# A change to a kernel

A Trainium2 kernel in raw Bass. Each change is traced through the code before it is run; then its result is given, and at the end why.

## The inputs

From the reference program:

~~~python
D_MODEL = 1024
BATCH = 1
SEQ = 256
DEPTH = 1
GRID_W = 64
CTX_LEN = 256
N_MIXERS = 4
N_MOD = 6
EPS = 1e-6
FFN_HIDDEN = -(-8 * D_MODEL // (3 * 256)) * 256
GLA_HEADS = 4
GLA_QK = D_MODEL // 2
GLA_VD = D_MODEL
GLA_DK = GLA_QK // GLA_HEADS
GLA_DV = GLA_VD // GLA_HEADS
GLA_RANK = 16
GLA_GATE_NORM = 16.0
GLA_CHUNK = 64
GLA_IN = 2 * GLA_QK + GLA_VD + D_MODEL + 2 * GLA_RANK
HY_SHORT = 3
HY_BANDS = 16
HY_EMB = 1 + 2 * HY_BANDS
HY_FILTER_DIM = 64
HY_DECAY_TARGET = 1e-2
HY_FAST_DECAY = 0.3
HY_SLOW_DECAY = 1.5
ML_HEADS = 4
ML_INNER = 2 * D_MODEL
ML_DH = ML_INNER // ML_HEADS
ML_BLOCK = 4
ML_NBLOCKS = ML_INNER // ML_BLOCK
ML_CONV = 3
ML_CHUNK = 64
S5_GROUP = 16
S5_GROUPS = D_MODEL // S5_GROUP
S5_STATE = 64
S5_DT_MIN = 1e-3
S5_DT_MAX = 1e-1
N_GLA = (DEPTH + 3) // N_MIXERS
N_HY = (DEPTH + 2) // N_MIXERS
N_ML = (DEPTH + 1) // N_MIXERS
N_S5 = DEPTH // N_MIXERS
CHUNK = 64
A_HEADS = 8
A_DK = 128
A_DV = 128
A_CONV = 4
A_W = A_HEADS * A_DV
B_HEADS = 16
def setup_inputs(seed=0):
    out = dict(first_inputs(seed))
    for name, value in second_inputs(seed + 1).items():
        if name != "x":
            out[name + "_2"] = value
    return out
def setup_inputs(seed=0):
    import zlib
    import numpy as np
    out = dict(_drawn_inputs(seed))
    spreads = {}
    factors = {'gla_norm_g': 5.529,
     'b_ada_2': 3.086,
     'b_gate_2': 8.0,
     'a_log_2': 5.908,
     'norm_a_2': 8.0,
     'rel_bias_2': 5.005,
     'ln1_b_2': 2.781,
     'b_conv_ffn_2': 7.932,
     'ln2_b_2': 2.849}
    for name, (base, spread) in spreads.items():
        noise = np.random.default_rng([zlib.crc32(name.encode()), seed]).standard_normal(out[name].shape)
        drawn = base * np.exp(spread * noise) if base else spread * noise
        out[name] = jnp.asarray(drawn.astype(out[name].dtype))
    for name, factor in factors.items():
        out[name] = (out[name] * factor).astype(out[name].dtype)
    return out
~~~

## The kernel

This version passes the check below. Parts that the changes do not touch are left out, as marked.

~~~python
from contextlib import ExitStack
import concourse.bass as bass
from concourse import mybir
import numpy as np
F32 = mybir.dt.float32
F32R = mybir.dt.float32r
I32 = mybir.dt.int32
ALU = mybir.AluOpType
ACT = mybir.ActivationFunctionType
AX_X = mybir.AxisListType.X
P = 128
D = 1024
KT = D // P
T = 256
# ... lines 15 to 20 left out
DH, DDK = 8, 128
# ... lines 22 to 63 left out
ADDED = [p for p, name in enumerate(SOLVE) if name in ("T2", "T4", "T8", "W")]
# ... lines 65 to 82 left out
def two_blocks(nc, panels, x, ctx_x, columns, c_rows, w_glr, w_gate, w_beta_a, head_rows, rel_bias, out):
    _, first, stream = plan_stream()
    place = {entry: n for n, entry in enumerate(stream)}
    with ExitStack() as ctx:
        def sb(name, shape, dt=F32, scope=ctx):
            return scope.enter_context(nc.sbuf_tensor(name, shape, dt))
        signals = {}
        def S(name):
            if name not in signals:
                signals[name] = ctx.enter_context(nc.semaphore(name))
            return signals[name]
        PB = ctx.enter_context(nc.psum_tensor("panel_banks", [P, TURNS, 512], F32))
        MB = ctx.enter_context(nc.psum_tensor("work_banks", [P, 4, 512], F32))
        raw = sb("raw", [P, RAW, HALF])
        whi = sb("w_hi", [P, PARTS, HALF], F32R)
        wlo = sb("w_lo", [P, PARTS, HALF], F32R)
        xt = sb("x_t", [P, KT, T])
        cols = sb("columns", [P, NCOL])
        ident = sb("ident", [P, P])
        ones = sb("ones", [P, T])
        twice_diag = sb("twice_diag", [P, P])
        cwide = sb("c_wide", [P, D])
        modc = sb("mod_cols", [P, 48, 2])
        mod2 = sb("mod2_cols", [P, 48])
        cact = sb("c_act", [P, 2, 8])
        sc_a = sb("scale_a", [P, 2, 8])
        gcol = sb("gate_cols", [P, 8])
        rs = sb("rs", [P, 512])
        eps = sb("eps", [P, 4])
        m16t, m16, d32, d64 = (rs[:, n * P:n * P + P] for n in range(4))
        dec = sb("g_decay", [P, 8, 4])
        ends = sb("g_ends", [P, 8])
        above = rs[:, T:T + P]
        below = rs[:, T + P:T + 2 * P]
# ... lines 117 to 123 stand in the diff
            hhi = sb("act_hi", [P, 16, T], F32R, scope)
            hlo = sb("act_lo", [P, 16, T], F32R, scope)
        sb("under_hi", [P, KT, T])
        bq = sb("band_q", [P, KT, T])
        sb("under_lo", [P, KT, T])
        bk = sb("band_k", [P, KT, T])
        def arena(name, size, scope):
            tensor, at = sb(name, [P, size], F32, scope), [0]
            def take(*shape, at_=None):
                n = int(np.prod(shape))
                start = at[0] if at_ is None else at_
                if at_ is None:
                    at[0] += n
                assert start + n <= size, (name, start + n, size)
                names = "abcd"[:len(shape)]
                view = tensor[:, start:start + n]
                if len(shape) > 1:
                    view = view.rearrange(f"p ({' '.join(names)}) -> p {' '.join(names)}",
                                          **{k: v for k, v in zip(names, shape)})
                return view
# ... lines 144 to 146 left out
        with ExitStack() as scope:
# ... lines 148 to 152 left out
            g_x = take(8, 2 * T)
            g_a = take(GH, 4, T, at_=take.at[0] - 4096)
            e_at = take.at[0]
# ... lines 156 to 158 left out
            g_soft = take(8, 2 * T)
            g_k3 = take(8, T, at_=e_at + 4096)
            g_q3 = take(8, T, at_=e_at + 6144)
            s_at = take.at[0]
# ... lines 163 to 170 stand in the diff
            mod_rows = take(8, 256, at_=GH * T)[0:4]
            row_sum = ends[0:4, 0:2]
            h1 = take(KT, 2 * T, at_=s_at)
            g_sq = take(GH, 2, T, at_=e_at + 2048)
            g_rs = take(GH, T, at_=e_at + 4096)
            assert s_at + 4096 <= WORK
        with ExitStack() as scope:
            fhi = sb("hidden_hi", [P, FT, T], F32R, scope)
            cparts = fhi[:, 0, 0:32].rearrange("p (a b) -> p a b", b=4)
            flo = sb("hidden_lo", [P, FT, T], F32R, scope)
# ... lines 181 to 189 left out
        with ExitStack() as scope:
            take = arena("mix_work", WORK, scope)
            m_at = take.at[0]
            qkv = take(24, T)
            zs = take(KT, T)
            kb = take(DH, T)
            eg = take(DH, T)
            vb = take(2, D)
            rs2 = vb.rearrange("p a b -> p (a b)")
            dm = take(DH, 384)
# ... lines 200 to 203 left out
            s_a, s_n, s_nt, s_u = ([take(8, P, at_=t_at + 1024 * n), take(8, P, at_=m_at + at)]
                                   for n, at in enumerate((10240 + 1024, 8192, 8192 + 1024, 10240)))
            a21 = take(8, P, at_=t_at + 4096)
            vn.append(take(D, at_=t_at))
# ... lines 208 to 214 stand in the diff
            bv = take(2, D, at_=m_at + 2048)
            bx = take(BH, T, at_=m_at + 8192)
            bp = take(2, 384, at_=m_at + 12288)
            bpt = take(2, 384, at_=m_at + 13056)
            bst = take(2, 8, at_=m_at + 13824)
            ga = take(16, T, at_=m_at + 14336)
            ya = take(KT, T, at_=m_at + 18432)
            yb = take(KT, T, at_=m_at + 20480)
            ob = take(KT, T, at_=m_at + 22528)
        rows_dram = nc.dram_tensor("delta_rows", (DH, 2 * T), F32)
        block = ctx.enter_context(nc.Block())
        @block.sync
        def _(sp):
# ... lines 228 to 243 left out
        def _(pool):
# ... lines 245 to 256 left out
            step(pool.memset(ones[:], 1.0))
            step(pool.memset(ident[:], 0.0))
            keep(ident[:], ALU.not_equal, 0, [[-1, P]], 1, 1.0)
# ... lines 260 to 269 left out
            step(pool.memset(twice_diag[:], 1.0))
            keep(twice_diag[:], ALU.not_equal, 0, [[-1, P]], 1, 2.0)
            step(pool.memset(eps[:, 0:1], EPS_RMS))
            step(pool.memset(eps[:, 1:2], EPS_LN))
# ... lines 274 to 282 stand in the diff
            step(pool.memset(above, 1.0))
            keep(above, ALU.is_ge, -1, [[-1, P]], 1)
            step(pool.memset(below, 1.0))
            keep(below, ALU.is_ge, -1, [[1, P]], -1)
# ... lines 287 to 291 left out
            for n, b in enumerate((0, 2)):
                pool.wait_ge(S("decay_diff"), n + 1)
                o = dm[:, :, b * P:b * P + P]
                pool.affine_select(out=o, in_=o, compare_op=ALU.is_ge, fill=NEG, base=0, pattern=[[0, DH], [1, P]],
                                   channel_multiplier=-1).then_inc(S("decay_masked"), 1)
        @block.tensor
        def _(pe):
# ... lines 299 to 303 left out
            def open_half(j, h):
                pe.wait_ge(S("parts_ready"), 2 * j + h + 1)
            def take_turn():
                t = turn[0]
                turn[0] += 1
                if t >= TURNS:
                    pe.wait_ge(S("panel_evacuated"), t - TURNS + 1)
                return t % TURNS
            def three_pass(out_, weights, moving, start, stop):
                (a_hi, a_lo), (b_hi, b_lo) = weights, moving
                for p, (a, b) in enumerate(((a_hi, b_hi), (a_hi, b_lo), (a_lo, b_hi))):
# ... lines 315 to 317 left out
            def quarter(j, h, m, b, x_unit, nf=1, ready=None):
                o = PB[:, b[m], :] if nf == 2 else PB[:, b[0], m * T:m * T + T]
                for k in range(4 * h, 4 * h + 4):
                    w0 = k % 4 * 256 + m * P
                    if ready and m == 0:
                        pe.wait_ge(S(ready), k + 1)
                    ins = three_pass(o, tuple(w[:, w0:w0 + P] for w in parts_of(j, k)),
                                     tuple(v[:, x_unit(k):x_unit(k) + nf, :] for v in (hhi, hlo)),
                                     start=(k == 0 and (nf == 2 or m == 0)), stop=(k == KT - 1))
                if m:
                    ins.then_inc(S("multiplied"), 1)
            def panel(j, x_unit, nf=1, ready=None):
                b = [take_turn() for _ in range(nf)]
                for h in range(2):
                    open_half(j, h)
                    for m in range(2):
                        quarter(j, h, m, b, x_unit, nf, ready)
# ... lines 335 to 349 left out
            def row_product(a):
                if a >= TURNS:
                    pe.wait_ge(S("rows_read"), a - TURNS + 1)
                for h in range(2):
# ... lines 354 to 361 left out
                    else:
                        v = 2 * SPLIT_ROWS.index(a) + h
                        pe.wait_ge(S("rows_lower"), v + 1)
                        for k in range(4):
                            for n, w in enumerate((whi, wlo)):
# ... lines 367 to 370 left out
            def turn_rows(q):
                for a in (2 * q, 2 * q + 1):
                    pe.wait_ge(S("rows_read"), a + 1)
                    for m in range(2):
                        o = MB[:, (q + 1) % 4, 4 * (a % 2) + 2 * m:4 * (a % 2) + 2 * m + 2]
                        rows = slice(m * P, m * P + P)
                        if a in WHOLE_ROWS:
                            ins = pe.transpose(o, mod_rows[0:2, a, rows], ident[0:2, 0:2])
                        else:
                            ins = pe.matmul(o, mod_rows[:, a, rows], row_sum, start=True, stop=True)
# ... lines 381 to 386 left out
            for k in range(4):
                ins = pe.matmul(MB[:, 0, :], ones[:, 0:P], sq1[:, k, :], start=(k == 0), stop=(k == 3))
# ... lines 389 to 401 left out
            pair = lambda k: 2 * k
            j = 0
            panel(j, pair, 2, "h1_lo")
            j += 1
# ... lines 406 to 421 stand in the diff
                j += 1
            def ctx_scores():
                pe.wait_ge(S("gate_biased"), 8)
                pe.wait_ge(S("ctx_keys"), 1)
# ... lines 426 to 431 left out
            def lat_scores():
                pe.wait_ge(S("lat_keys"), 1)
                for h in range(GH):
                    pe.wait_ge(S("ctx_weights"), h + 1)
                    for n, (key, query) in enumerate(((g_k1[:, h, 0:P], g_q1[:, h, 0:P]), (g_k2[:, 0, h, :], g_q2[:, 0, h, :]),
# ... lines 437 to 456 left out
            def gla_norm(h):
                pe.wait_ge(S("gla_squares"), h + 1)
                for v in range(2):
                    ins = pe.matmul(PB[:, h // 2, (h % 2) * T:(h % 2) * T + T], ones[:, 0:P], g_sq[:, h, v, :],
# ... lines 461 to 463 left out
            for i in range(4):
# ... lines 465 to 475 left out
                token_panel(j, pair, [(0, 0), (0, P), (1, 0), (1, P)])
# ... lines 477 to 506 left out
            for i in range(22):
                panel(j, single, ready=None if i else "h2_lo")
                j += 1
            def project_hidden(j, first_turn, name):
                turn[0] = first_turn
                banks = {}
                def part(f, m):
                    if m // 2 not in banks:
                        banks[m // 2] = take_turn()
# ... lines 516 to 519 left out
                def tile(f, ms):
                    open_half(j, f % 2)
                    pe.wait_ge(S(name), f + 1)
                    for m in ms:
                        ins = part(f, m)
                    return ins
                for i in range(11):
# ... lines 527 to 535 left out
                    else:
                        for n in range(2):
                            open_half(j, n)
                            pe.wait_ge(S(name), f + n + 1)
                        for m in range(KT):
                            for n in range(2):
                                ins = part(f + n, m)
# ... lines 543 to 550 left out
            for r in range(4):
                norm_part("squares", 8, r, sq2)
            for i in range(12):
                panel(j, single, ready=None if i else "h3_lo")
# ... lines 555 to 574 stand in the diff
                                    start=True, stop=True)
                ins.then_inc(S("qk_sums"), 1)
            filled, held = [0], []
            def fill(step):
                while filled[0] < FILL.get(step, 0):
                    q = filled[0]
                    if q % 4 == 0:
                        held[:] = [take_turn()]
                    if q % 2 == 0:
                        open_half(j + q // 4, q // 2 % 2)
                    if not 48 <= q < 64:
                        quarter(j + q // 4, q // 2 % 2, q % 2, held, single)
# ... lines 587 to 592 left out
            pe.wait_ge(S("tok_ready"), 1)
# ... lines 594 to 600 left out
            for r, (rhs, tj, ti) in enumerate(((kb, 0, 0), (kb, 1, 1), (kb, 0, 1), (qkv, 0, 0), (qkv, 1, 1), (qkv, 0, 1))):
# ... lines 602 to 605 left out
                for h in range(DH):
# ... lines 607 to 610 left out
            def solve_step(t, p):
# ... lines 612 to 625 left out
                for m in range(8):
                    if p < 15:
                        o = MB[:, 2 * t + m // 4, (m % 4) * P:(m % 4) * P + P]
                        if lhs is None:
                            ins = pe.transpose(o, (u if p == 0 else tt)[:, m, :], ident[:])
# ... lines 631 to 713 left out
            def band_out(h):
                pe.wait_ge(S("probs_turned"), h + 1)
                r = slice(BDH * (h % 2), BDH * (h % 2) + BDH)
                if h % 4 == 0:
                    out_bank[:] = [take_turn()]
                o = PB[r, out_bank[0], (h // 2 % 2) * T:(h // 2 % 2) * T + T]
                vcols = slice(h * BDH, h * BDH + BDH)
# ... lines 721 to 735 left out
            for _ in range(4):
                panel(j, upper)
                j += 1
            pe.wait_ge(S("ob_lo"), 1)
            for _ in range(4):
                panel(j, single)
                j += 1
            for i in range(4):
                panel(j, upper, ready=None if i else "merged_lo")
# ... lines 745 to 750 left out
            for i in range(22):
                panel(j, single, ready=None if i else "h4_lo")
# ... lines 753 to 760 left out
        def _(act):
            def exp_table():
                act.preload_act_table_set("natural_log_exp_and_others")
            act.dma_start(cols[:], columns).then_inc(S("columns_landed"), 16)
            act.dma_start(xt[:], x).then_inc(S("x_landed"), 16)
            act.dma_start(xc, ctx_x).then_inc(S("ctx_landed"), 16)
# ... lines 767 to 773 stand in the diff
                steps[0] += 1
                ins.then_inc(S("act_step"), 1)
                act.wait_ge(S("act_step"), steps[0])
            def upper_half(v):
                while done[0] <= min(v, 2 * N_SPLIT - 1):
# ... lines 779 to 793 left out
            def factor(out_, sums, n, which, name):
                then(act.activation(out_, sums, ACT.Ln, scale=1.0 / n, bias=eps[:, which:which + 1]))
                act.activation(out_, out_, ACT.Exp, scale=-0.5).then_inc(S(name), 1)
# ... lines 797 to 818 left out
            def h1_upper(q):
                for k in (2 * q, 2 * q + 1):
                    for s in range(2):
                        act.wait_ge(S("h1_scaled"), 2 * k + s + 1)
                        o = h1[:, k, s * T:s * T + T]
                        ins = act.activation(o, o, ACT.Identity, bias=modc[:, k, s:s + 1])
                    ins.then_inc(S("h1_ready"), 1)
                for k in (2 * q, 2 * q + 1):
                    act.wait_ge(S("h1_ready"), k + 1)
                    act.activation(hhi[:, 2 * k:2 * k + 2, :].rearrange("p a b -> p (a b)"), h1[:, k, :], ACT.Copy)\
# ... lines 829 to 858 left out
            def pair(b):
# ... lines 860 to 866 left out
            for d in range(2):
                x4, e4 = (v[:, 4 * d:4 * d + 4, :] for v in (g_x, g_soft))
                act.wait_ge(S("gate_biased"), 4 * d + 4)
                then(act.activation(e4, x4, ACT.Abs))
                then(act.activation(e4, e4, ACT.Exp, scale=-1.0))
                act.activation(e4, e4, ACT.Ln, bias=eps[:, 2:3]).then_inc(S("gate_soft"), 1)
            def decays(d):
                act.wait_ge(S("cumulated"), d + 1)
                q4, k4, dec4 = g_q1[:, 4 * d:4 * d + 4, :], g_k1[:, 4 * d:4 * d + 4, :], dec[:, 4 * d:4 * d + 4, :]
                act.activation(k4, q4, ACT.Exp, scale=-1 / 16).then_inc(S("gate_exp"), 1)
# ... lines 877 to 885 left out
            for i in range(2):
                decays(i)
                product(j)
                act.activation(g_q[:, 2 * i:2 * i + 2, :], pair(bank()), ACT.Copy).then_inc(S("panel_evacuated"), 1)
                upper_parts(j + 2)
                j += 1
            for i in range(4):
                product(j)
                act.activation(g_r[:, 2 * i:2 * i + 2, :], pair(bank()), ACT.Silu).then_inc(S("panel_evacuated"), 1)
# ... lines 895 to 905 left out
            for h in range(GH):
                act.wait_ge(S("ctx_scores"), h + 1)
                act.activation(g_a[:, h, 2:4, :], pair(MB[:, h, :]), ACT.Copy).then_inc(S("ctx_weights"), 1)
            for i in range(4):
# ... lines 910 to 918 left out
                if i == 0:
                    for h in range(GH):
                        act.wait_ge(S("lat_scores"), h + 1)
                        act.activation(g_a[:, h, 0:2, :], pair(MB[:, h, :]), ACT.Copy).then_inc(S("lat_weights"), 1)
# ... lines 923 to 944 left out
            def evacuate_scaled(b, r, scale):
                act.activation(sq2[:, 2 * r:2 * r + 2, :], pair(b), ACT.Square).then_inc(S("squares"), 1)
# ... lines 947 to 959 left out
            def flat(v):
                return v.rearrange("p a b -> p (a b)")
# ... lines 962 to 972 left out
            upper_tiles("h2_scaled", lambda k: h2[:, k, :], "h2_hi", bias=lambda k: modc[:, 24 + k, 0:1])
# ... lines 974 to 995 left out
            for r in range(4):
                hidden_out(0, r)
                b = bank()
                act.activation(sq2[:, 2 * r:2 * r + 2, :], pair(b), ACT.Square).then_inc(S("squares"), 1)
                for m in range(2):
                    f = 2 * r + m
                    ins = act.activation(y1[:, f, :], b[:, m * T:m * T + T], ACT.Identity, scale=gcol[:, f:f + 1])
                ins.then_inc(S("panel_evacuated"), 1)
            act.wait_ge(S("norm_sum"), 4)
# ... lines 1005 to 1016 stand in the diff
                b = bank()
                for m in range(2):
                    ins = act.activation(cy[:, i % 2, m, :], b[:, m * T:m * T + T], ACT.Identity,
                                         scale=col("conv_a_2", 72 + 2 * i + m))
                ins.then_inc(S("conv_begun"), 1)
                upper_parts(j + 2)
                if i == 0:
                    delta_rows()
                act.wait_ge(S("conv_done"), i + 1)
                act.activation(qkv[:, 2 * i:2 * i + 2, :], cy[:, i % 2, :, :], ACT.Silu)\
# ... lines 1027 to 1035 stand in the diff
                if i in (6, 10):
                    n = i // 10
                    act.wait_ge(S("panel_evacuated"), first["qkv"][1] + 4 * n + 4)
                    act.activation(sq3[:, 8 * n:8 * n + 8, :], qkv[:, 8 * n:8 * n + 8, :], ACT.Square)\
                        .then_inc(S("qk_squares"), 1)
                j += 1
            taken = [0]
            def tend(step):
                while 2 * taken[0] + 2 <= tended(step):
                    g = taken[0]
                    upper_half(2 * j + g + PARTS)
                    if g % 2 and g < 32:
# ... lines 1048 to 1051 left out
                        act.activation(dst, pair(bank()), ACT.Copy, scale=BDH ** -0.5 if i // 4 == 1 else 1.0)\
# ... lines 1053 to 1057 left out
            act.activation(rs2, all_banks, ACT.Ln, bias=eps[:, 0:1]).then_inc(S("sums_read"), 1)
            act.wait_ge(S("sums_read"), 1)
            act.activation(rs2, rs2, ACT.Exp, scale=-0.5).then_inc(S("qk_factor"), 1)
            tend("k_sums")
            act.wait_ge(S("qk_sums"), 2)
            act.activation(rsq, all_banks, ACT.Ln, bias=eps[:, 0:1]).then_inc(S("sums_read"), 1)
            act.wait_ge(S("decay_diff"), 3)
            act.wait_ge(S("decay_masked"), 2)
            act.activation(flat(dm), flat(dm), ACT.Exp).then_inc(S("decay_exp"), 1)
            act.wait_ge(S("sums_read"), 2)
            act.activation(rsq, rsq, ACT.Exp, scale=-0.5).then_inc(S("qk_factor"), 1)
# ... lines 1069 to 1071 left out
            for p in range(len(SOLVE)):
                for t in range(2):
                    dst = {"A": s_a, "N2": s_u, "N2T": s_n, "N4": s_nt, "N4T": s_u, "N8": s_n, "T": s_nt, "U": s_u}\
                        .get(SOLVE[p])
                    if dst:
                        act.wait_ge(S(f"solve_product{t}"), p + 1)
                        if p < 15:
                            ins = act.activation(flat(dst[t]), flat(MB[:, 2 * t:2 * t + 2, :]), ACT.Copy)
# ... lines 1080 to 1093 left out
            for c, name in enumerate(("begun", "corrected")):
                act.wait_ge(S("corrected"), c + 1)
                act.activation(vn[c], flat(MB[:, 0:2, :]), ACT.Copy).then_inc(S("v_new"), 1)
# ... lines 1097 to 1105 left out
            for b in range(4):
                act.wait_ge(S("delta_out"), b + 1)
                act.activation(odq[:, 2 * b:2 * b + 2, :], pair(MB[:, b, :]), ACT.Square).then_inc(S("delta_squares"), 1)
# ... lines 1109 to 1114 left out
            def evacuate_gates(i):
                act.wait_ge(S("multiplied"), 2 * (j + 16 + i) + 2)
                b = bank()
                for m in range(2):
                    ins = act.activation(ga[:, 2 * i + m, :], b[:, m * T:m * T + T], ACT.Identity,
                                         bias=col("b_gate_2", 2 * i + m))
# ... lines 1121 to 1127 left out
            for h in range(BH):
# ... lines 1129 to 1138 left out
                if h % 4 == 3:
                    act.wait_ge(S("band_out"), h + 1)
                    act.activation(ob[:, 2 * g:2 * g + 2, :], pair(bank()), ACT.Copy).then_inc(S("panel_evacuated"), 1)
# ... lines 1142 to 1146 left out
            act.activation(flat(hhi[:, 8:16, :]), flat(od), ACT.Copy).then_inc(S("oa_hi"), 1)
# ... lines 1148 to 1153 left out
            act.activation(flat(hhi[:, 0:8, :]), flat(ob), ACT.Copy).then_inc(S("ob_hi"), 1)
# ... lines 1155 to 1171 left out
            for i in range(4):
                product(j)
                b = bank()
                for m in range(2):
                    f = 2 * i + m
                    ins = act.activation(y3[:, f, :], b[:, m * T:m * T + T], ACT.Identity,
                                         scale=mod2[:, 16 + f:17 + f])
# ... lines 1179 to 1181 left out
            def layer_norm(count, name, dst, done_name):
                act.wait_ge(S("ln_sum"), count)
                act.activation(rs[:, 0:T], MB[:, 0, 0:T], ACT.Copy, scale=1.0 / D).then_inc(S("ln_mean"), 1)
# ... lines 1185 to 1202 left out
            for i in range(22):
                product(j)
                b = bank()
                for m in range(2):
                    ins = act.activation(f_u[:, i % 2, m, :], b[:, m * T:m * T + T], ACT.Identity,
                                         scale=col("conv_ffn_2", 88 + 22 * m + i),
                                         bias=col("b_conv_ffn_2", 22 * m + i))
# ... lines 1210 to 1222 left out
            for r in range(4):
                hidden_out(1, r)
                b = bank()
                for m in range(2):
                    f = 2 * r + m
                    ins = act.activation(y3[:, f, :], b[:, m * T:m * T + T], ACT.Identity,
                                         scale=mod2[:, 40 + f:41 + f])
# ... lines 1230 to 1232 left out
        def _(dve):
            done = [0]
            steps = [0]
            def then(ins):
                steps[0] += 1
                ins.then_inc(S("dve_step"), 1)
                dve.wait_ge(S("dve_step"), steps[0])
# ... lines 1240 to 1250 left out
            def flat(v):
                return v.rearrange("p a b -> p (a b)")
# ... lines 1253 to 1259 left out
            def accumulate_half():
# ... lines 1261 to 1267 left out
                dve.tensor_tensor_reduce(raw[:, u % RAW, :], raw[:, u % RAW, :], cwide[:], 1.0, 0.0,
                                         ALU.mult, ALU.add, dst).then_inc(S("accumulated"), 1)
# ... lines 1270 to 1273 left out
            dve.tensor_tensor(row_sum, ident[0:4, 0:2], ident[0:4, 2:4], ALU.add)
# ... lines 1275 to 1281 left out
            then(ins)
            dve.tensor_tensor(sq1[:, 0:4, 0:T], sq1[:, 0:4, 0:T], sq1[:, 4:8, 0:T], ALU.add).then_inc(S("squares_folded"), 1)
            dve.wait_ge(S("input_squares"), 2)
            dve.tensor_tensor(sq1[:, 0:4, T:2 * T], sq1[:, 0:4, T:2 * T], sq1[:, 4:8, T:2 * T], ALU.add)\
# ... lines 1286 to 1292 left out
            def h1_scale(q):
                f = 2 * q
                dve.wait_ge(S("rows_turned"), q + 1)
                for n in range(2):
                    ins = dve.tensor_tensor(modc[:, 8 * n + f:8 * n + f + 2, :],
                                            MB[:, (q + 1) % 4, 4 * n:4 * n + 4].rearrange("p (a b) -> p a b", b=2),
                                            over_tokens(col("mod_b", 8 * n + f, 2), 2), ALU.add)
                ins.then_inc(S("mods_read"), 1)
                dve.wait_ge(S("mods_read"), q + 1)
                for n in range(2):
                    ins = dve.scalar_tensor_tensor(sc_a[:, n, f:f + 2], modc[:, 8 + f:10 + f, n], 1.0, col("norm_g", f, 2),
                                                   ALU.add, ALU.mult)
                then(ins)
                dve.wait_ge(S("norm_factor"), 1)
                for k in (f, f + 1):
                    for n in range(2):
                        dve.scalar_tensor_tensor(h1[:, k, n * T:n * T + T], (xt[:], xc)[n][:, k, :],
                                                 sc_a[:, n, k:k + 1], rs[:, n * T:n * T + T], ALU.mult, ALU.mult)\
                            .then_inc(S("h1_scaled"), 1)
            def h1_lower(q):
                for k in (2 * q, 2 * q + 1):
                    dve.wait_ge(S("h1_hi"), k + 1)
                    lower(flat(hlo[:, 2 * k:2 * k + 2, :]), h1[:, k, :], flat(hhi[:, 2 * k:2 * k + 2, :]), "h1_lo")
# ... lines 1316 to 1322 left out
            lower_rows(7)
            h1_scale(2)
            lower_parts(0)
            h1_lower(2)
# ... lines 1327 to 1340 stand in the diff
                x4, e4 = flat(g_x[:, 4 * d:4 * d + 4, :]), flat(g_soft[:, 4 * d:4 * d + 4, :])
                then(dve.scalar_tensor_tensor(x4, x4, 0.0, e4, ALU.min, ALU.subtract))
                x4 = x4 if d == 0 else x4[:, ::-1]
                then(dve.tensor_tensor_scan(x4, resets, x4, 0.0, ALU.mult, ALU.add))
                lower_half(6 + d)
                lat = g_x[:, 4 * d:4 * d + 4, 0:T].rearrange("p h (t c) -> p h t c", c=P)
# ... lines 1347 to 1354 left out
                dve.tensor_scalar(ends[:, 4 * d:4 * d + 4], g_x[:, 4 * d:4 * d + 4, T + end], 1 / 16, None, ALU.mult)\
# ... lines 1356 to 1363 left out
            then(ins)
            lower_parts(5)
            dve.wait_ge(S("panel_evacuated"), first["gla_r"][1])
            for d in range(2):
                q4 = g_q1[:, 4 * d:4 * d + 4, :]
                ins = dve.scalar_tensor_tensor(flat(q4), flat(q4), GDK ** -0.5, flat(g_q), ALU.mult, ALU.mult)
            then(ins)
# ... lines 1371 to 1389 left out
            for b, mask in ((0, above), (1, below)):
                dve.wait_ge(S("other_scores"), b + 1)
                diag = g_a[:, :, b, b * P:b * P + P]
                then(dve.copy_predicated(diag, over_tiles(mask.bitcast(I32), GH),
# ... lines 1394 to 1443 left out
            def add_normed(r):
                dve.wait_ge(S("dve_step"), steps[0])
                dve.tensor_tensor(group(xt, r), group(xt, r), group(y1, r), ALU.add).then_inc(S("x_new"), 1)
# ... lines 1447 to 1452 left out
            then(dve.scalar_tensor_tensor(sc_a[:, 0, :], modc[:, 32:40, 0], 1.0, col("norm_g", 16, 8),
                                          ALU.add, ALU.mult))
# ... lines 1455 to 1461 left out
            staggered(lambda k: dve.scalar_tensor_tensor(h2[:, k, :], xt[:, k, :], sc_a[:, 0, k:k + 1],
                                                         rs[:, 0:T], ALU.mult, ALU.mult)
                      .then_inc(S("h2_scaled"), 1),
                      lambda k: lower_tile(k, h2[:, k, :], "h2", bias=modc[:, 24 + k, 0:1]))
# ... lines 1466 to 1484 left out
            for i in range(11):
# ... lines 1486 to 1489 left out
                if i == 1:
                    dve.wait_ge(S("accumulated"), 48)
                    then(dve.tensor_tensor(modc[:, 40:48, 0], modc[:, 40:48, 0], col("mod_b", 40, 8), ALU.add))
                    dve.tensor_tensor(gcol[:], modc[:, 40:48, 0], col("norm_g", 24, 8), ALU.mult)\
                        .then_inc(S("gains_ready"), 1)
                    then(dve.tensor_tensor(mod2[:, 0:16], mod2[:, 0:16], col("b_ada_2", 0, 16), ALU.add))
                    then(dve.tensor_scalar(sc_a[:, 1, :], mod2[:, 8:16], 1.0, None, ALU.add))
            dve.wait_ge(S("panel_evacuated"), first["qkv"][1])
            def make_h3(k):
                if k % 2 == 0:
                    normed(4, k // 2)
                    add_normed(k // 2)
                    dve.wait_ge(S("x_new"), 5 + k // 2)
                dve.tensor_scalar(h3[:, k, :], xt[:, k, :], sc_a[:, 1, k:k + 1], mod2[:, k:k + 1],
                                  ALU.mult, ALU.add).then_inc(S("h3_ready"), 1)
# ... lines 1505 to 1520 stand in the diff
                                  rows[:, :, P - 1:P].to_broadcast([DH, 2, P]), rows, ALU.subtract)\
                    .then_inc(S("rows_ready"), 1)
            t0 = first["qkv"][1]
            for i in range(12):
# ... lines 1525 to 1527 left out
                for s in range(1, 4):
                    for m in range(2):
                        o = cy[:, i % 2, m, s:T]
                        ins = dve.scalar_tensor_tensor(o, b[:, m * T:m * T + T - s],
                                                       col("conv_a_2", 24 * (3 - s) + 2 * i + m), o,
                                                       ALU.mult, ALU.add)
                    if s < 3:
                        then(ins)
                ins.then_inc(S("conv_done"), 1)
                lower_parts(j + 2)
                if i == 0:
                    delta_rows()
                if i == 5:
                    dve.wait_ge(S("tok_rows"), 1)
                    dve.tensor_copy(mod_flat[:, 0:48], MB[:, 0, 0:48]).then_inc(S("tok_ready"), 1)
                j += 1
            taken = [0]
            def tend(step):
                while 2 * taken[0] + 2 <= tended(step):
                    lower_half(2 * j + taken[0] + PARTS)
                    taken[0] += 1
            dve.wait_ge(S("rows_spread"), 32)
            dve.wait_ge(S("tok_ready"), 1)
            dve.wait_ge(S("panel_evacuated"), first["z"][1])
            for b, ti, tj, row, op in ((0, 0, 0, 0, ALU.subtract), (2, 1, 1, 0, ALU.subtract), (1, 1, 0, 2, ALU.add)):
# ... lines 1553 to 1556 left out
            dve.tensor_tensor(flat(kc), flat(kc), rs2, ALU.mult).then_inc(S("qk_normed"), 1)
            dve.wait_ge(S("qk_normed"), 1)
            dve.tensor_tensor(flat(kb), flat(kb), flat(kc), ALU.mult).then_inc(S("kb_ready"), 1)
            tend("k_sums")
            dve.wait_ge(S("qk_factor"), 2)
            dve.scalar_tensor_tensor(flat(qkv[:, 0:8, :]), flat(qkv[:, 0:8, :]), DDK ** -0.5, rsq,
# ... lines 1563 to 1569 left out
            for r, (dst, decay) in enumerate(((s_u[0], blocks[0]), (s_u[1], blocks[2]), (a21, blocks[1]),
# ... lines 1571 to 1578 left out
            then(ins)
            for t in range(2):
                ins = dve.tensor_tensor(tt_[:, 8 * t:8 * t + 8, :], s_nt[t], over_tiles(ident[:], 8), ALU.add)
            then(ins)
            for p, name in enumerate(SOLVE):
                for t in range(2):
# ... lines 1585 to 1589 left out
                    if p in ADDED:
                        dve.wait_ge(S(f"solve_product{t}"), p + 1)
                        op = ALU.subtract if name == "W" else ALU.add
# ... lines 1593 to 1613 left out
            dve.tensor_tensor(vb[:, 1, :], vb[:, 1, :], flat(MB[:, 2:4, :]), ALU.subtract).then_inc(S("rhs_ready"), 1)
# ... lines 1615 to 1660 left out
            def merge(i):
                dve.wait_ge(S("panel_evacuated"), first["branch_b"][1] + i + 1)
                then(dve.tensor_tensor(group(yb, i), group(yb, i), ga[:, 8 + 2 * i:10 + 2 * i, :], ALU.mult))
                dve.tensor_tensor(group(ya, i), group(ya, i), group(yb, i), ALU.add).then_inc(S("merged"), 1)
# ... lines 1665 to 1692 left out
            dve.tensor_tensor(mod2[:, 16:40], mod2[:, 16:40], col("b_ada_2", 16, 24), ALU.add).then_inc(S("mod2_ready"), 1)
# ... lines 1694 to 1711 left out
            def h4(k):
                dve.wait_ge(S("x3_ready"), k + 1)
                dve.tensor_scalar(h2[:, k, :], xt[:, k, :], sc_a[:, 1, k:k + 1], mod2[:, 24 + k:25 + k],
                                  ALU.mult, ALU.add).then_inc(S("h4_ready"), 1)
# ... lines 1716 to 1814 left out
~~~

## The check

Each version is built for the chip and then run in the instruction-level simulator with its race detector on. The run must end, and the outputs must be finite and agree with the reference within bounds. A version can fail by a data race, a semaphore race, a deadlock, NaN or inf, wrong values, a read of memory that it has not written, or a refusal by the build. The simulator fills memory that was never written with NaN and refuses most reads of bytes that still belong to an earlier tile.

## Change 1, to the kernel above

~~~diff
--- before.py
+++ after.py
@@ -117,7 +117,7 @@
         mod_flat = modc[:].rearrange("p a b -> p (a b)")
         gl_tok = mod_flat[:, 0:48].rearrange("p (a b c) -> p a b c", a=3, b=2)
         w_ba = sb("w_beta_a", [P, KT, 16])
-        hrow = sb("head_rows", [DH, 2])
+        hrow = sb("head_rows", [40, 2])[32:40]
         def col(name, i=0, n=1):
             return cols[:, COL[name] + i:COL[name] + i + n]
         with ExitStack() as scope:
@@ -163,8 +163,8 @@
             g_q2 = take(2, GH, P)
             g_k2 = take(2, GH, P)
             g_o = take(GH, 2, T)
-            wgp = take(8 * P, at_=e_at)[0:32, :]
-            glr = take(2 * T, at_=e_at + 1024)[0:32, :]
+            wgp = take(8 * P, at_=e_at)
+            glr = take(P, at_=e_at + 1024)
             wgl = take(KT, 32, at_=e_at + 1536)
             xc = take(KT, T, at_=e_at + 2048)
             sq1 = take(KT, 2 * T, at_=e_at + 4096)
@@ -208,7 +208,8 @@
             sq3 = take(16, T, at_=t_at)
             h3 = take(KT, T, at_=m_at + 10240)
             cy = take(2, 2, T, at_=m_at + 17408)
-            hm = take(8, T, at_=m_at + 18432)[0:DH]
+            hm = take(8, T, at_=m_at + 18432)
+            hb, hm = hm[0:DH], hm[32:40]
             vt_ = qkv[:, 16:24, :]
             od = take(DH, T, at_=m_at + 4096)
             odq = take(DH, T, at_=m_at)
@@ -274,9 +275,10 @@
             step(pool.memset(eps[:, 2:3], 1.0))
             step(pool.memset(wgp, 0.0))
             assert made[0] == CONSTANTS, made[0]
-            for d in range(2):
-                pool.dma_start(wgp[16 * d:16 * d + 16, 512 * d:512 * d + 512], w_gate[d])\
-                    .then_inc(S("gate_w_landed"), 16)
+            for g in range(4):
+                for d in range(2):
+                    pool.dma_start(wgp[32 * g + 16 * d:32 * g + 16 * d + 16, 512 * d:512 * d + 512], w_gate[d])\
+                        .then_inc(S("gate_w_landed"), 16)
             pool.wait_ge(S("h1_lo"), KT)
             step(pool.memset(resets, 1.0))
             step(pool.memset(resets.rearrange("p (a b) -> p a b", b=T)[:, :, 0], 0.0))
@@ -406,16 +408,30 @@
             pe.wait_ge(S("wgl_landed"), 16)
             pe.wait_ge(S("mods_read"), 4)
             for k in range(KT):
-                ins = pe.matmul(MB[0:32, 0, :], wgl[:, k, :], h1[:, k, :], start=(k == 0), stop=(k == KT - 1))
-            ins.then_inc(S("glr_sum"), 1)
-            pe.wait_ge(S("gate_w_landed"), 32)
+                for g in range(4):
+                    ins = pe.matmul(MB[32 * g:32 * g + 32, 0, 0:P], wgl[:, k, :], h1[:, k, g * P:g * P + P],
+                                    start=(k == 0), stop=(k == KT - 1))
+                    if k == KT - 1:
+                        ins.then_inc(S("glr_sum"), 1)
+            def gate_products(d):
+                for i in range(4):
+                    for g in range(4):
+                        rows = slice(32 * g, 32 * g + 32)
+                        c = (4 * d + i) * P
+                        ins = pe.matmul(MB[:, g, i * P:i * P + P], wgp[rows, c:c + P], glr[rows, :], start=True, stop=True)
+                        if i == 3:
+                            ins.then_inc(S("gate_sum"), 1)
+            pe.wait_ge(S("gate_w_landed"), 128)
             pe.wait_ge(S("glr_ready"), 1)
-            for i in range(8):
-                if i >= 3:
-                    pe.wait_ge(S("gate_biased"), i - 2)
-                pe.matmul(MB[:, i % 3, :], wgp[:, i * P:i * P + P], glr, start=True, stop=True)\
-                    .then_inc(S("gate_sum"), 1)
-            panel(j, pair, 2)
+            gate_products(0)
+            b = [take_turn() for _ in range(2)]
+            for h in range(2):
+                open_half(j, h)
+                for m in range(2):
+                    quarter(j, h, m, b, pair, 2)
+                if h == 0:
+                    pe.wait_ge(S("gate_biased"), 4)
+                    gate_products(1)
             j += 1
             for _ in range(6):
                 panel(j, pair)
@@ -555,20 +571,21 @@
                 j += 1
                 if i == 4:
                     pe.wait_ge(S("rows_ready"), 1)
-                    for n in range(3):
+                    for n, (rows, r) in enumerate(((hm, 32), (hb, 0), (hm, 32))):
                         for t in range(2):
                             ins = pe.transpose(MB[:, 0, (n * 2 + t) * DH:(n * 2 + t) * DH + DH],
-                                               hm[:, n, t * P:t * P + P], ident[0:DH, 0:DH])
+                                               rows[:, n, t * P:t * P + P], ident[r:r + DH, r:r + DH])
                     ins.then_inc(S("tok_rows"), 1)
                 if i:
                     continue
                 pe.wait_ge(S("small_landed"), 32)
                 pe.wait_ge(S("norm_factor"), 4)
-                for part in range(2):
-                    for k in range(KT):
-                        ins = pe.matmul(MB[0:DH, 0, part * T:part * T + T], w_ba[:, k, part * 8:part * 8 + 8],
+                for k in range(KT):
+                    for part in range(2):
+                        ins = pe.matmul(MB[32 * part:32 * part + DH, 0, 0:T], w_ba[:, k, part * 8:part * 8 + 8],
                                         h3[:, k, :], start=(k == 0), stop=(k == KT - 1))
-                ins.then_inc(S("beta_a_sum"), 1)
+                        if k == KT - 1:
+                            ins.then_inc(S("beta_a_sum"), 1)
             def qk_norm(part):
                 for b in range(4):
                     ins = pe.matmul(MB[:, b, :], ones[:, 0:P], sq3[:, part * 8 + 2 * b:part * 8 + 2 * b + 2, :],
@@ -767,7 +784,7 @@
             act.dma_start(cwide[:], bass.AP(c_rows.tensor, 0, [[0, P], [1, D]])).then_inc(S("c_landed"), 16)
             act.dma_start(wgl, w_glr).then_inc(S("wgl_landed"), 16)
             act.dma_start(w_ba[:], w_beta_a).then_inc(S("small_landed"), 16)
-            act.dma_start(hrow[:], head_rows).then_inc(S("small_landed"), 16)
+            act.dma_start(hrow, head_rows).then_inc(S("small_landed"), 16)
             done = [0]
             steps = [0]
             def then(ins):
@@ -1005,12 +1022,12 @@
             factor(rs[:, 0:T], MB[:, 0, 0:T], D, 0, "norm_factor")
             upper_tiles("h3_ready", lambda k: h3[:, k, :], "h3_hi")
             def delta_rows():
-                act.wait_ge(S("beta_a_sum"), 1)
-                act.activation(hm[:, 1, :], MB[0:DH, 0, 0:T], ACT.Exp, scale=-1.0)
-                act.activation(hm[:, 4, :], MB[0:DH, 0, T:2 * T], ACT.Abs, bias=hrow[:, 1:2]).then_inc(S("rows_act"), 1)
+                act.wait_ge(S("beta_a_sum"), 2)
+                act.activation(hb[:, 1, :], MB[0:DH, 0, 0:T], ACT.Exp, scale=-1.0)
+                act.activation(hm[:, 4, :], MB[32:40, 0, 0:T], ACT.Abs, bias=hrow[:, 1:2]).then_inc(S("rows_act"), 1)
                 act.wait_ge(S("rows_act"), 1)
                 then(act.activation(hm[:, 4, :], hm[:, 4, :], ACT.Exp, scale=-1.0))
-                act.activation(hm[:, 4, :], hm[:, 4, :], ACT.Ln, bias=eps[0:DH, 2:3])
+                act.activation(hm[:, 4, :], hm[:, 4, :], ACT.Ln, bias=eps[32:40, 2:3])
                 act.activation(hrow[:, 0:1], hrow[:, 0:1], ACT.Exp).then_inc(S("rows_act"), 1)
             for i in range(12):
                 product(j)
@@ -1027,9 +1044,10 @@
                     .then_inc(S("panel_evacuated"), 1)
                 if i == 3:
                     act.wait_ge(S("rows_ready"), 1)
-                    act.dma_start(rows_dram[:, :], flat(hm[:, 0:2, :])).then_inc(S("rows_stored"), 16)
+                    act.dma_start(rows_dram[:, 0:T], hm[:, 0, :]).then_inc(S("rows_stored"), 16)
+                    act.dma_start(rows_dram[:, T:2 * T], hb[:, 1, :]).then_inc(S("rows_stored"), 16)
                 if i == 5:
-                    act.wait_ge(S("rows_stored"), 16)
+                    act.wait_ge(S("rows_stored"), 32)
                     for n, dst in enumerate((eg, kb)):
                         act.dma_start(dst, bass.AP(rows_dram, n * T, [[0, P], [2 * T, DH], [1, T]]))\
                             .then_inc(S("rows_spread"), 16)
@@ -1327,14 +1345,17 @@
             h1_scale(3)
             h1_lower(3)
             lower_parts(1)
-            dve.wait_ge(S("glr_sum"), 1)
-            dve.tensor_copy(glr, MB[0:32, 0, :]).then_inc(S("glr_ready"), 1)
+            dve.wait_ge(S("glr_sum"), 4)
+            dve.tensor_copy(glr, MB[:, 0, 0:P]).then_inc(S("glr_ready"), 1)
             lower_half(4)
-            for i in range(8):
-                dve.wait_ge(S("gate_sum"), i + 1)
-                dve.tensor_scalar(g_x[:, i, :], MB[:, i % 3, :], col("gla_b_gate", i), None, ALU.add)\
-                    .then_inc(S("gate_biased"), 1)
+            def gate_bias(d):
+                dve.wait_ge(S("gate_sum"), 4 * d + 4)
+                for i in range(4):
+                    dve.tensor_scalar(g_x[:, 4 * d + i, :].rearrange("p (a b) -> p a b", a=4), MB[:, :, i * P:i * P + P],
+                                      col("gla_b_gate", 4 * d + i), None, ALU.add).then_inc(S("gate_biased"), 1)
+            gate_bias(0)
             lower_parts(2)
+            gate_bias(1)
             dve.wait_ge(S("constants"), GLA_CONSTANTS)
             for d in range(2):
                 dve.wait_ge(S("gate_soft"), d + 1)
@@ -1505,16 +1526,16 @@
             staggered(make_h3, lambda k: lower_tile(k, h3[:, k, :], "h3"), behind=1)
             def delta_rows():
                 dve.wait_ge(S("rows_act"), 1)
-                then(dve.tensor_scalar(hm[:, 1, :], hm[:, 1, :], 1.0, None, ALU.add))
-                dve.reciprocal(hm[:, 1, :], hm[:, 1, :])
-                dve.tensor_scalar(hm[:, 3, :], MB[0:DH, 0, T:2 * T], hrow[:, 1:2], 0.0, ALU.add, ALU.max)
+                then(dve.tensor_scalar(hb[:, 1, :], hb[:, 1, :], 1.0, None, ALU.add))
+                dve.reciprocal(hb[:, 1, :], hb[:, 1, :])
+                dve.tensor_scalar(hm[:, 3, :], MB[32:40, 0, 0:T], hrow[:, 1:2], 0.0, ALU.add, ALU.max)
                 dve.wait_ge(S("rows_act"), 2)
                 then(dve.tensor_scalar(hrow[:, 0:1], hrow[:, 0:1], -1.0, None, ALU.mult))
                 then(dve.tensor_tensor(hm[:, 5, :], hm[:, 3, :], hm[:, 4, :], ALU.add))
                 then(dve.tensor_scalar(hm[:, 3, :], hm[:, 5, :], hrow[:, 0:1], None, ALU.mult))
                 for t in range(2):
                     ts = slice(t * P, t * P + P)
-                    ins = dve.tensor_tensor_scan(hm[:, 0, ts], ones[0:DH, 0:P], hm[:, 3, ts], 0.0, ALU.mult, ALU.add)
+                    ins = dve.tensor_tensor_scan(hm[:, 0, ts], ones[32:40, 0:P], hm[:, 3, ts], 0.0, ALU.mult, ALU.add)
                 then(ins)
                 rows = hm[:, 0, :].rearrange("p (c t) -> p c t", t=P)
                 dve.tensor_tensor(hm[:, 2, :].rearrange("p (c t) -> p c t", t=P),
~~~

### Trace

1. Hunks in order:
 - `hrow` moves to partitions 32:40 of a [40, 2] tensor.
 - `wgp` and `glr` take 128 partitions; `glr` shrinks to 128 columns.
 - `hm` splits into `hb` (partitions 0:8) and `hm` (32:40).
 - Pool issues eight `gate_w_landed` DMAs in place of two.
 - PE forms the low-rank sum in four quadrants of MB bank 0, then gate products from four row groups into banks 0..3, the second set inside panel 1.
 - PE's row transposes read `hm`, `hb`, `hm`; the beta/decay sums go to partitions 0:8 and 32:40 of bank 0.
 - ACT: `hrow` DMA, `delta_rows`, two stores to `rows_dram`, `rows_stored` waited at 32.
 - DVE: `glr` copy, `gate_bias(d)`, `delta_rows` on the new partitions.

2. Space. `wgp` spans e_at..+1024, `glr` +1024..+1152, `wgl` +1536..+1792: disjoint. `hm` keeps its columns m_at+18432..20480, and `cy` ends at 17408+1024 = 18432. `head_rows` is tiny.

3. Who writes `wgp`? `step(pool.memset(wgp, 0.0))` now covers 128 partitions. Then for g = 0..3, d = 0,1 each DMA fills partitions 32g+16d..+16, columns 512d..+512: g=0,d=0 rows 0:16; g=3,d=1 rows 112:128. Eight increments of 16 give 128, matching `pe.wait_ge(S("gate_w_landed"), 128)`. The total is complete, so no partial count can satisfy it.

4. Low-rank sum. At k=0, g=0..3 each matmul has start set and writes MB[32g:32g+32, 0, 0:128]. Does the start of g=1 erase g=0's accumulation? The Trainium skill's PSUM page says the clear covers the bank times only the quadrants written, so the four groups are independent. At k=7 four increments reach `glr_sum` 4, which DVE awaits. Group g holds tokens 128g..128g+127. Earlier use of bank 0 by `turn_rows(3)` is closed by `mods_read` 4.

5. Gate products. i=0, g=0: rows 0:32, bank 0, columns 0:128; i=3, g=3: rows 96:128, bank 3, columns 384:512. Each row tile owns its own bank. `glr_ready` closes the read of bank 0. Banks 1..3 were read by DVE before `mods_read` 4. The increments come only at i=3, so 4 per d; DVE waits 4, then 8. Matmuls complete in program order. `gate_bias` reads [P, 4, 128] and writes `g_x` in token order g*128: the right layout.

6. Could `gate_products(1)` overwrite unread d=0 results? It waits for `gate_biased` 4, the last of `gate_bias(0)`. Could ACT overwrite `wgp` after `gate_biased` 4 by writing `g_soft`? `g_soft` is allocated after lines 156 to 158, with `g_k3` at e_at+4096 and `g_q3` at e_at+6144. Its exact base is hidden. The former version also let ACT start after 4 biases while PE still read `wgp`, so this is no new access; it does not decide the verdict.

7. Deadlock around panel 1. PE runs h=0 from halves lowered by `lower_parts(1)`, waits on `gate_biased` 4, issues `gate_products(1)`, then h=1. DVE does `lower_half(4)`, `gate_bias(0)`, `lower_parts(2)`, `gate_bias(1)`. ACT's loop waits for `gate_biased` 8 at d=1, so `lower_parts(2)` must find its upper halves issued before that. The ACT lines 829 to 866 that would show it are left out. DVE's `lower_half(6)` lies in the d=0 trip, and ACT's `decays(0)` waits on `cumulated`, so ACT issues those halves before `decays`; whether they precede the d loop is unseen. No cycle is shown.

8. Beta and decay sums. k=0 part 0 writes MB[0:8, 0, 0:256], part 1 writes MB[32:40, 0, 0:256]. Quadrants 0 and 1 keep separate bits; the row group is the full 128 for both. Two increments meet `act.wait_ge(S("beta_a_sum"), 2)`. DVE follows `rows_act` 1.

9. `delta_rows` operands. ACT reads MB[32:40] with bias `hrow` at 32 and `eps[32:40]`. DVE uses `ones[32:40]` with `hm` at 32: same quadrant for both SBUF inputs. `hb` row 1 is written by ACT, then DVE. `hm` rows 0, 2, 3, 4, 5 are each written before reading. Slot 1 of `hm` and slot 0 of `hb` are never read. The stores read `hm` slot 0 and `hb` slot 1 after `rows_ready`; two of 16 match the wait at 32, and the two DRAM column ranges match the spread reads.

10. Transposes. n=0 reads `hm`, partitions 32:40, with `ident[32:40, 32:40]`, and writes MB[:, 0, 0:16] over t=0,1. n=1 reads `hb`, partitions 0:8, and writes columns 16:32. n=2 returns to partitions 32:40, columns 32:48. The identity blocks are right, so the values are right if the writes do not interfere. Are they ordered in the array? K is 8, so the operand's start partition selects the row tile: row group 1, then 0, then 1. All six write bank 0 over all four quadrants.

11. The Trainium skill's PSUM page states that different row tiles may not access one bank at the same time, that software must synchronise them, and that such writes raise a collision from 4 fp32 columns upward. Its TensorE page says distinct row groups run concurrently, a few ns apart. Here each transpose writes 8 columns. Between n=0,t=1 and n=1,t=0, and again between n=1 and n=2, the loop has no wait; the only semaphore is `tok_rows`, on the last. In-order completion does not stop the streams overlapping. Formerly all six came from partitions 0:8, one row tile. Step 5 keeps one bank per row tile; this place does not.

12. Weighing. Token layout, clears, counts and stores close. The hidden ACT order in step 7 is a possible hang, not shown. The fault visible in printed lines is the unordered pair of row tiles writing MB bank 0 in the `tok_rows` transposes, reached at i == 4 of the qkv panels. The forecast is a PSUM bank conflict reported as a data race, with some doubt whether the detector follows row tiles.

Verdict before the run: it fails with a data race (chance of passing: 38 in 100).

### Result

The version failed with a data race.

~~~text
PsumBankConflict: PSUM bank conflict (core 0): PE WRITE(work_banks) and the earlier PE WRITE(work_banks) both use PSUM bank 4, partitions 0-31, and nothing orders them: the earlier instruction is PE instruction #3086 and engine PE is only synchronized with PE instructions through #2988. PSUM collision: two Tensor Engine matmuls from different row tiles (stationary operands at SBUF partitions 32 and 0, tiling mode 32x128) write the same PSUM bank quadrant (partitions 0-127 and 0-127) without ordering. The PE array runs different row tiles of one tiling mode concurrently; on trn2 this is NRT error 1004 (PSUM_COLLISION) at 4 or more fp32 columns per matmul and silently wrong sums at 1-2 columns.
Prior Instruction I-4232 :  PE Matmult out=[dt.float32@work_banks_set+8:[[2048, 128], [1, 8]]] in=[dt.float32@ident_set+4128:[[128, 8], [1, 8]], dt.float32@mix_work_set+837760:[[25600, 8], [1, 128]]] start_tensor_calc=True stop_tensor_calc=True is_transpose=True tile_size=(32, 128) tile_position=(32, 0) 
Current Instruction I-4233 :  PE Matmult out=[dt.float32@work_banks_set+16:[[2048, 128], [1, 8]]] in=[dt.float32@ident_set:[[128, 8], [1, 8]], dt.float32@mix_work_set+18688:[[25600, 8], [1, 128]]] start_tensor_calc=True stop_tensor_calc=True is_transpose=True tile_size=(32, 128) tile_position=(0, 0) 
~~~

## Why change 1 failed

Another version passed the same check. Against the failing version:

~~~diff
--- before.py
+++ after.py
@@ -573,7 +573,7 @@
                     pe.wait_ge(S("rows_ready"), 1)
                     for n, (rows, r) in enumerate(((hm, 32), (hb, 0), (hm, 32))):
                         for t in range(2):
-                            ins = pe.transpose(MB[:, 0, (n * 2 + t) * DH:(n * 2 + t) * DH + DH],
+                            ins = pe.transpose(MB[:, n % 2, (n * 2 + t) * DH:(n * 2 + t) * DH + DH],
                                                rows[:, n, t * P:t * P + P], ident[r:r + DH, r:r + DH])
                     ins.then_inc(S("tok_rows"), 1)
                 if i:
@@ -1560,7 +1560,9 @@
                     delta_rows()
                 if i == 5:
                     dve.wait_ge(S("tok_rows"), 1)
-                    dve.tensor_copy(mod_flat[:, 0:48], MB[:, 0, 0:48]).then_inc(S("tok_ready"), 1)
+                    dve.tensor_copy(mod_flat[:, 16:32], MB[:, 1, 16:32])
+                    dve.tensor_copy(mod_flat[:, 0:48].rearrange("p (a b) -> p a b", a=3)[:, 0::2, :],
+                                    MB[:, 0, 0:48].rearrange("p (a b) -> p a b", a=3)[:, 0::2, :]).then_inc(S("tok_ready"), 1)
                 j += 1
             taken = [0]
             def tend(step):
~~~

The second hunk of the change that touches PE's rows makes six transposes in one loop, `for n, (rows, r) in enumerate(((hm, 32), (hb, 0), (hm, 32)))`, all writing `MB[:, 0, ...]`. With K = 8 the operands' start partition picks the row tile: 32, then 0, then 32. I-4232 is n=0, t=1 (offset +8, tile_position (32, 0)). I-4233 is n=1, t=0 (offset +16, tile_position (0, 0)). No wait stands between them; the loop's only increment is `tok_rows` after the last. The message calls the bank PSUM bank 4.

The deciding rule is in the Trainium skill's PSUM page and in the message: different row tiles of one tiling mode may not write one bank and quadrant unordered. Disjoint columns do not help. In the old code all six operands came from partitions 0:8, one row tile.

The repair's `MB[:, n % 2, ...]` sends the row-0 tile to bank 1 and leaves both row-32 passes in bank 0, so each row tile has its own bank. The split `tensor_copy` pair gathers columns 16:32 from bank 1 and the rest from bank 0. This removes the conflict itself.

A chip would be harmed: each transpose writes 8 fp32 columns, and the page gives error 1004 from 4 columns upward. No chip run is shown.

The trace in hindsight. The forecast was right. Steps 10 and 11 decided it; step 11 even named the boundary n=0,t=1 to n=1,t=0 that the message reports. Step 6 is loose in the words "this is no new access": PE formerly read `wgp` on partitions 0:32, and now on 32:128 as well. Its conclusion holds: ACT writes `g_soft` on all partitions, so an overlap with the `wgp` columns read after `gate_biased` 4 would already have been a race in the version that passed. Where `g_soft` lies rested on left-out lines. Step 7 also rested on left-out ACT lines, and its order for `lower_half(6)` was a guess. The passing version keeps those lines and ends without a race or hang, which settles both doubts for the check only; on a chip, not run. The message also settles step 12's doubt: the detector follows row tiles.

To carry over. When a change moves a small-K matmul or transpose operand to another 32-partition group, list the row tile and the PSUM bank of each neighbouring TensorE write, and look for two row tiles in one bank and quadrant with nothing ordering them.
